# A change to a kernel

A Trainium2 kernel in Tile. Each change is traced through the code before it is run; then its result is given, and at the end why.

## The inputs

From the reference program:

~~~python
D_MODEL = 2048
BATCH = 1
SEQ = 256
DEPTH = 1
ATT_HEADS = 16
ATT_KV_HEADS = 2
HEAD_DIM = 64
ATT_WIDTH = ATT_HEADS * HEAD_DIM
KV_WIDTH = ATT_KV_HEADS * HEAD_DIM
GROUP = ATT_HEADS // ATT_KV_HEADS
WINDOW = 128
BLOCK = 128
ROT_DIM = HEAD_DIM // 4
ROPE_THETA = 500000.0
HG_HEADS = 8
HG_EXPAND = 128
HG_HEAD_V = 128
HG_F_WIDTH = HG_HEADS * HG_EXPAND
HG_V_WIDTH = HG_HEADS * HG_HEAD_V
CHUNK = 64
N_LB = DEPTH + 1
FFN_HIDDEN = ((8 * D_MODEL // 3 + 255) // 256) * 256
N_MOD = 6
IN_COLS = ATT_WIDTH + 2 * KV_WIDTH + 2 * HG_F_WIDTH + 2 * HG_V_WIDTH + 2 * D_MODEL
EPS = 1e-6
PLE_DIM = 256
ATT_HEAD_DIM = 64
ATT_WIDTH_2 = D_MODEL // 2
ATT_HEADS_2 = ATT_WIDTH_2 // ATT_HEAD_DIM
BAND_CHUNKS = 9
MAX_REL_DIST = 256
GLA_HEADS = 4
GLA_WIDTH = D_MODEL // 2
GLA_DV = GLA_WIDTH // GLA_HEADS
GLA_KEY_WIDTH = GLA_WIDTH // 2
GLA_DK = GLA_KEY_WIDTH // GLA_HEADS
GLA_GATE_RANK = 16
GLA_GATE_TAU = 16.0
MIX_WIDTH = ATT_WIDTH_2 + GLA_WIDTH
D_FF = 5632
CONV_WIDTH = 3
def setup_inputs(seed=0):
    out = dict(first_inputs(seed))
    for name, value in second_inputs(seed + 1).items():
        if name != "x":
            out[name + "_2"] = value
    return out
def setup_inputs(seed=0):
    import zlib
    import numpy as np
    out = dict(_drawn_inputs(seed))
    spreads = {}
    factors = {'attn_sinks': 2.68,
     'hg_lower_bounds': 3.502,
     'gla_norm_w_2': 3.563,
     'b_ffn_conv_2': 4.668,
     'norm_ple_w_2': 27.221,
     'att_rel_bias_2': 3.854}
    for name, (base, spread) in spreads.items():
        noise = np.random.default_rng([zlib.crc32(name.encode()), seed]).standard_normal(out[name].shape)
        drawn = base * np.exp(spread * noise) if base else spread * noise
        out[name] = __import__('jax').numpy.asarray(drawn.astype(out[name].dtype))
    for name, factor in factors.items():
        out[name] = (out[name] * factor).astype(out[name].dtype)
    return out
~~~

## The kernel

This version passes the check below. Parts that the changes do not touch are left out, as marked.

~~~python
from contextlib import ExitStack
import numpy as np
import concourse.bass as bass
import concourse.tile as tile
from concourse import mybir
F32 = mybir.dt.float32
F32R = mybir.dt.float32r
I32 = mybir.dt.int32
U8 = mybir.dt.uint8
AF = mybir.ActivationFunctionType
ALU = mybir.AluOpType
AX = mybir.AxisListType
PSUM = bass.MemoryType.PSUM
D = 2048
T = 256
# ... lines 16 to 22 stand in the diff
def _ffn(name, w_up, w_down):
    out = []
    for pi, (t0, nt) in enumerate(PARTS):
        for i in range(nt // 2):
            c = 128 * (t0 + 2 * i)
            out.append((f"{name}u{t0 // 2 + i}", w_up, _r(c, 256) + _r(FF + c, 256), _r(0, KD), "A"))
        for j in range(4):
            out.append((f"{name}d{pi}_{j}", w_down, _r(512 * j, 512), _r(t0, nt), "A"))
    return out
def _groups():
    g = []
    al = _r(0, KD)
    def w1(name, c, n, form="A"):
        g.append((name, "w_in", _r(c, n), al, form))
    w1("st", 2304, 1024, "S")
    g[-1][2].extend(_r(3328, 1024))
    w1("q0", 0, 512)
    w1("q1", 512, 512)
    w1("kv", 1024, 256)
    w1("qh0", 1280, 512, "C")
    w1("qh1", 1792, 512, "C")
    for j in range(4):
        w1(f"ga{j}", 5376 + 512 * j, 512, "C")
        g.append((f"ya{j}", "w_attn_proj", _r(512 * j, 512), _r(0, 8), "C"))
    w1("g0", 4352, 512, "C")
    w1("g1", 4864, 512, "C")
    for j in range(4):
        w1(f"gh{j}", 7424 + 512 * j, 512, "C")
        g.append((f"yh{j}", "w_hgrn_proj", _r(512 * j, 512), _r(0, 8), "C"))
    for j in range(4):
        g.append((f"o{j}", "w_out", _r(512 * j, 512), al, "A"))
    for j in range(4):
        g.append((f"pp{j}", "w_ple_proj_2", _r(512 * j, 512), _r(0, 2), "C"))
    g += _ffn("f", "w_ffn_in", "w_ffn_out")
    def w2(name, c, n, form="A"):
        g.append((name, "w_in_2", _r(c, n), al, form))
    w2("kg", 3584, 512)
    w2("qg", 3072, 512)
    w2("lr", 6144, 128)
    w2("vg0", 4096, 512, "B")
    w2("vg1", 4608, 512, "B")
    for j in range(2):
        w2(f"ka{j}", 1024 + 512 * j, 512)
        w2(f"qa{j}", 512 * j, 512)
        w2(f"va{j}", 2048 + 512 * j, 512, "B")
    w2("rg0", 5120, 512)
    w2("rg1", 5632, 512)
    for j in range(4):
        g.append((f"p{j}", "w_out_2", _r(512 * j, 512), _r(0, 4) + _r(8, 8) + _r(4, 4), "A"))
    g += _ffn("s", "w_ffn_up_2", "w_ffn_down_2")
    for j in range(4):
        g.append((f"pg{j}", "w_ple_gate_2", _r(512 * j, 512), al, "A"))
    return g
def _half_units():
    hus = []
    for gi, (name, w, cols, kts, form) in enumerate(_groups()):
        if form == "S":
            for kt in kts:
                for h in range(2):
                    hus.append((gi, [kt], (1024 * h, 1024 * h + 1024), kt == 0, kt == KD - 1))
            continue
        nk = 1024 // len(cols)
        for a in range(0, len(kts), nk):
            hus.append((gi, kts[a:a + nk], (0, len(cols)), a == 0, a + nk >= len(kts)))
    return hus
def _pack_weights(inputs):
# ... lines 89 to 91 left out
    for i, (gi, kts, rng, _, _) in enumerate(hus):
        name, w, cols, _, _ = groups[gi]
        cols = cols[rng[0]:rng[1]]
# ... lines 95 to 107 left out
        for j, kt in enumerate(kts):
# ... lines 109 to 122 left out
NV = _o
LEVELS = (1, 2, 4, 8, 16, 32)
def _consts():
# ... lines 126 to 128 left out
    ones = np.ones((128, 128), np.float32)
# ... lines 130 to 137 left out
    band = np.where((rel >= 0) & (rel < 128), 0.0, NEG).astype(np.float32)
# ... lines 139 to 147 left out
    cf = np.concatenate([ident, ones, rot, swap, band, small], axis=1)
# ... lines 149 to 157 left out
    cu = np.concatenate([x.astype(np.int32) for x in masks], axis=1)
    return cf, cu
NCF = 128 * 4 + 256 + 8
NCU = 128 * 6 + 256 + 256
def _pack(inputs):
    a = {k: np.asarray(v) for k, v in inputs.items()}
    vec = np.empty((128, NV), np.float32)
    for n, c in _VECS:
        v = a[n].reshape(-1, 128)
        vec[:, _VOFF[n]:_VOFF[n] + c] = v.T
    ada = np.ascontiguousarray(a["w_ada"][0].T).reshape(96, 128, 2048)
    xT = np.ascontiguousarray(a["x"][0].T.reshape(KD, 128, T).transpose(1, 0, 2))
    pT = np.ascontiguousarray(a["p_2"][0, 0].T.reshape(2, 128, T).transpose(1, 0, 2))
    cf, cu = _consts()
    return {
        "x": xT, "p": pT, "c": a["c"].reshape(1, D), "pos": a["positions"].reshape(1, T),
        "ada": ada, "w": _pack_weights(a), "vec": vec,
        "sink": a["attn_sinks"].reshape(1, 16), "bias": a["att_rel_bias_2"][0],
        "gup": a["w_gla_gate_up_2"][0], "cf": cf, "cu": cu,
    }
_SHAPES = {
    "x": (128, KD, T), "p": (128, 2, T), "c": (1, D), "pos": (1, T), "ada": (96, 128, 2048),
    "w": (len(_half_units()) // 2, 128, 2048), "vec": (128, NV), "sink": (1, 16),
    "bias": (16, 513), "gup": (16, 512), "cf": (128, NCF), "cu": (128, NCU),
}
class Tiles:
    def __init__(self, model, name, width, dt=F32):
        self.model, self.name, self.width, self.dt = model, name, width, dt
        self.per = 1024 // width
        self.slots = {}
    def __getitem__(self, kt):
        i = kt // self.per
        if i not in self.slots:
            self.slots[i] = self.model.slot(self.name, self.dt).rearrange("p (k c) -> p k c", c=self.width)
        return self.slots[i][:, kt % self.per, :]
class Model:
    def __init__(self, ctx, tc, ins, out, dbg=None):
# ... lines 195 to 203 stand in the diff
        self.pst = pool("pst", 6, space=PSUM)
        self.pmi = pool("pmi", 2, space=PSUM)
        self.n = 0
        self.bgq = []
        self.active = []
# ... lines 209 to 211 left out
    def nm(self, s):
        self.n += 1
        return f"{s}_{self.n}"
    def t(self, tag="t", shape=(128, 256), dt=F32, **k):
        return self.tp.tile(list(shape), dt, tag=tag, name=self.nm(tag), **k)
    def m(self, tag, shape, dt=F32, bufs=1):
        return self.mp.tile(list(shape), dt, tag=tag, name=self.nm(tag), bufs=bufs)
    def slot(self, name, dt=F32):
        return self.s4.tile([128, 1024], dt, tag="s4", name=self.nm(name))
    def f32s(self, name):
        return Tiles(self, name, 256)
    def hls(self, name):
        return Tiles(self, name, 512, F32R)
    def misc(self):
        return self.pmi.tile([128, 512], F32, tag="mi", name=self.nm("mi"))
    def act(self, out, in_, func=AF.Copy, **k):
        self.nc.scalar.activation(out=out, in_=in_, func=func, **k)
    def tt(self, out, a, b, op):
        self.nc.vector.tensor_tensor(out=out, in0=a, in1=b, op=op)
    def add(self, out, a, b):
        self.tt(out, a, b, ALU.add)
    def mul(self, out, a, b):
        self.tt(out, a, b, ALU.mult)
# ... lines 235 to 243 left out
    def mm(self, out, lhsT, rhs, start=True, stop=True):
        self.nc.tensor.matmul(out, lhsT, rhs, start=start, stop=stop, skip_group_check=True)
    def vcol(self, name, i):
        o = _VOFF[name] + i
        return self.vec[:, o:o + 1]
    def vcols(self, name, i, n):
        o = _VOFF[name] + i
        return self.vec[:, o:o + n]
    def split(self, dst, kt, src):
        d = dst[kt]
        self.act(d[:, 0:256], src)
        self.sub(d[:, 256:512], src, d[:, 0:256].bitcast(F32))
    def lin(self, ps, out=None):
        lo = self.t("lo", bufs=2)
        self.act(lo, ps[:, 256:512])
        if out is None:
            out = self.t()
        self.add(out, ps[:, 0:256], lo)
        return out
    def rstd_from(self, ps, dim, out):
# ... lines 264 to 295 stand in the diff
        self.cu = self.cst.tile([128, NCU], U8, name="cu")
        self.ST = [self.cst.tile([128, 256], F32, name=f"ST{i}") for i in range(2)]
# ... lines 298 to 311 stand in the diff
        self.groups, self.hus = _groups(), _half_units()
        self.gidx = {g[0]: i for i, g in enumerate(self.groups)}
        gstart = {}
        for i, h in enumerate(self.hus):
            if h[2]:
                gstart[self.groups[h[0]][0]] = i
        at = {}
        def spread(units, a, b):
            for n, u in enumerate(units):
# ... lines 321 to 361 stand in the diff
        self.sub(lo, r, hi.bitcast(F32))
# ... lines 363 to 375 stand in the diff
            self.sp += 1
            self.load_ahead()
    def do_mm(self, i):
        gi, kts, rng, first, last = self.hus[i]
        name, _, cols, allk, form = self.groups[gi]
        nc_ = rng[1] - rng[0]
        hi, lo = self.conv.pop(i)
        hi = hi.rearrange("p (k c) -> p k c", c=nc_)
        lo = lo.rearrange("p (k c) -> p k c", c=nc_)
        if form == "S":
            sub = [("C", 0, 8)] if rng[0] == 0 else [("B", 0, 2), ("B", 512, 2)]
        else:
            sub = [(form, 0, nc_ // 128 if form != "B" else 2)]
        if first:
            gps = []
            for f, c0, nb in sub:
# ... lines 392 to 395 left out
                else:
                    gps += [self.bank(misc=(form == "S" and c0 == 512)) for _ in range(nb)]
            if form == "S" and rng[0]:
# ... lines 399 to 401 left out
        bank = self.gps2 if form == "S" and rng[0] else self.gps
        rt = self.rhs
        n = 0
        for f, c0, nb in sub:
            for b in range(nb):
                ps = bank[n]
                n += 1
                for j, kt in enumerate(kts):
                    st = first and j == 0
                    en = last and j == len(kts) - 1
                    xt = rt[kt]
                    if f == "B":
                        xh, xl = xt[:, 128 * b:128 * b + 128], xt[:, 256 + 128 * b:384 + 128 * b]
                        self.mm(ps, xh, hi[:, j, c0:c0 + 512], st, False)
                        self.mm(ps, xh, lo[:, j, c0:c0 + 512], False, False)
                        self.mm(ps, xl, hi[:, j, c0:c0 + 512], False, en)
                        continue
                    wh, wl = hi[:, j, 128 * b:128 * b + 128], lo[:, j, 128 * b:128 * b + 128]
                    if f == "A":
                        self.mm(ps, wh, xt, st, False)
                        self.mm(ps[:, 0:256], wl, xt[:, 0:256], False, en)
                    else:
                        self.mm(ps, wh, xt[:, 0:256], st and b % 2 == 0, False)
                        self.mm(ps, wh, xt[:, 256:512], False, False)
                        self.mm(ps, wl, xt[:, 0:256], False, en)
    def bank(self, misc=False):
        if misc:
            return self.misc()
        return self.pst.tile([128, 512], F32, tag="st", name=self.nm("st"))
    def later(self, d, fn, *a):
        self.pending.append([d, lambda: fn(*a)])
    def bg_step(self):
# ... lines 434 to 440 left out
        while self.bgq:
            kind = self.bgq[0][0]
            stag = {"att": 2, "hgrn": 8, "gla": 3, "misc": 99}[kind]
            if any(a[0] == kind and a[2] < stag for a in self.active):
                break
            self.active.append(self.bgq.pop(0) + [0])
# ... lines 447 to 452 left out
    def ensure(self, cond):
        while not cond():
            assert self.bgq or self.active or self.pending
            self.bg_step()
    def bg_drain(self):
        self.ensure(lambda: not (self.bgq or self.active or self.pending))
# ... lines 459 to 478 stand in the diff
            self.bg_step()
        self.finish()
    def before(self, name):
        pre = name.rstrip("0123456789_")
        if pre in ("q", "kv", "qh", "ga", "g", "gh", "fu", "su", "kg", "qg", "lr", "vg", "ka", "qa", "va", "rg", "pg"):
# ... lines 484 to 487 left out
            self.rhs = self.attn
        elif name == "g1":
            self.ensure(lambda: self.hg_done >= 8)
        elif pre == "yh":
# ... lines 492 to 499 stand in the diff
        elif pre in ("fd", "sd"):
            self.rhs = self.hid
        elif name == "kg":
            self.post_ffn()
            self.rhs = self.h
        elif name == "rg0":
            pass
        elif name == "p0":
            self.ensure(lambda: self.att2_done == 8)
            self.rhs = self.yhl
        elif name == "su0" or name == "pg0":
            self.h = self.hn
            self.rhs = self.h
    def after(self, name, ps):
        pre = name.rstrip("0123456789_")
        getattr(self, "af_" + pre)(name[len(pre):], ps)
    def square_to(self, acc, src, first):
        if first:
            self.act(acc, src, AF.Square)
        else:
            sq = self.t()
            self.act(sq, src, AF.Square)
            self.add(acc, acc, sq)
    def col_sum(self, acc):
        r = self.misc()
        self.mm(r[:, 0:256], self.ones, acc)
        return r[:, 0:256]
    def first_sums(self):
        sq = [self.slot("sq") for _ in range(2)]
        for i in range(4):
            src = self.xt.slots[i].rearrange("p k c -> p (k c)")
            if i < 2:
                self.act(sq[i], src, AF.Square)
            else:
                w = self.slot("sq")
                self.act(w, src, AF.Square)
                self.add(sq[i - 2], sq[i - 2], w)
        self.add(sq[0], sq[0], sq[1])
        self.add(sq[0][:, 0:512], sq[0][:, 0:512], sq[0][:, 512:1024])
# ... lines 539 to 547 stand in the diff
        G = self.G[:, kt:kt + 1]
        self.stt(G, self.mod[:, 16 + kt:17 + kt], 1.0, self.vcol("g_pre_mix", kt), ALU.add, ALU.mult)
        self.norm_tile(kt, G, self.mod[:, kt:kt + 1])
    def norm_tile(self, kt, G, shift):
        n = self.t()
        self.mul(n, self.x(kt), self.rstd)
        d = self.h[kt]
        self.act(d[:, 0:256], n, AF.Identity, scale=G, bias=shift)
        h = self.t()
        self.act(h, n, AF.Identity, scale=G, bias=shift)
        self.sub(d[:, 256:512], h, d[:, 0:256].bitcast(F32))
    def lower_bounds(self):
# ... lines 560 to 567 left out
        self.add(w[:, 0, :], w[:, 1, :], w[:, 2, :])
        self.nc.vector.reciprocal(w[:, 0, :], w[:, 0, :])
        self.mul(self.lb, w[:, 1, :], w[:, 0, :])
        self.ts(self.omlb, self.lb, -1.0, ALU.mult, 1.0, ALU.add)
    def rope_tables(self):
        pi = self.t(dt=I32)
        self.nc.sync.dma_start(pi, self.ins["pos"].to_broadcast([128, T]))
        rr = self.m("k1", (128, 256), bufs=5)
        pf, ang, fr = self.t("sum", bufs=4), self.t("sum", bufs=4), self.t("sum", bufs=4)
        ahi = self.m("X", (128, 256), F32R, bufs=4)
        self.nc.vector.tensor_copy(pf, pi)
        self.ts(ang, pf, self.invf, ALU.mult)
# ... lines 580 to 583 left out
        cs, rem = [], inv2pi
        for _ in range(4):
# ... lines 586 to 588 left out
            cs.append(float(c))
            rem -= c
        magic = 1.5 * 2.0 ** 23
        terms = [(ahi.bitcast(F32), cs[0]), (ahi.bitcast(F32), cs[1]), (alo, cs[0]),
                 (ahi.bitcast(F32), cs[2]), (alo, cs[1]), (ahi.bitcast(F32), cs[3]), (alo, cs[2])]
        acc = None
        def frac(dst, v):
            k = self.t()
            self.ts(k, v, magic, ALU.add)
            self.ts(k, k, magic, ALU.subtract)
            self.sub(dst, v, k)
        for n, (a, c) in enumerate(terms):
            yield
            v = self.t()
            self.ts(v, a, c, ALU.mult)
            frac(fr if n else rr, v)
            if n:
                self.add(rr, rr, fr)
        yield
        frac(rr, rr)
        self.cos = self.m("k1", (128, 256), bufs=5)
        self.sin = self.m("k1", (128, 256), bufs=5)
        lim = 3.1415925
        w = self.t()
        self.ts(w, rr, 6.283185307179586, ALU.mult)
        self.ts(w, w, lim, ALU.min, -lim, ALU.max)
        self.act(self.sin, w, AF.Sin)
        yield
        v = self.t()
        self.ts(v, rr, 0.25, ALU.add)
        frac(rr, v)
        self.ts(w, rr, 6.283185307179586, ALU.mult)
        self.ts(w, w, lim, ALU.min, -lim, ALU.max)
        self.act(w, w, AF.Sin)
        self.ts(self.cos, w, self.rm, ALU.mult, self.rm1, ALU.add)
        self.rope_ready = True
    def rope(self, src, dst):
        r = self.misc()
        self.mm(r[:, 0:256], self.rot, src)
# ... lines 628 to 630 left out
        self.mul(b, src, self.cos)
        self.add(dst, a, b)
    def af_q(self, rest, ps):
# ... lines 634 to 640 left out
        for b in range(4):
            q = self.qT[4 * j + b]
            self.later(1 + b, self.rope, q, q)
    def af_kv(self, rest, ps):
        self.kr = [self.m("k1", (128, 256), bufs=5) for _ in range(2)]
        self.vn = self.m("k1", (128, 256), bufs=5).rearrange("p (a b) -> p a b", a=2)
# ... lines 647 to 654 left out
        def g():
            r = self.misc()
            self.mm(r[:, 0:256], self.swap, self.kr[0])
# ... lines 658 to 661 left out
        self.later(1, f)
        self.later(2, g)
    def softmax_max(self, mx, nh, sink=None):
# ... lines 665 to 670 left out
        self.ts(w[:, 0, :], mx, -1.0, ALU.mult)
        return w
    def softmax_exp(self, lm, w, nh, sink=None):
        if sink is not None:
            self.act(w[:, 1, :], w[:, 1, :], AF.Exp)
        for h in range(nh):
            for t in range(2):
                sl = lm[:, h, 0:256] if t == 0 else lm[:, h, 256:384]
                c = 2 * h + t
                self.act(sl, sl, AF.Exp, bias=w[:, 0, c:c + 1], accum_out=w[:, 2, c:c + 1])
    def softmax_den(self, w, sink=None):
        if sink is not None:
            self.add(w[:, 2, :], w[:, 2, :], w[:, 1, :])
        self.nc.vector.reciprocal(w[:, 3, :], w[:, 2, :])
    def p_transpose(self, P):
        PT = self.m("PT", (128, 2, 384))
        for e in range(2):
            r = self.misc()
            for a in range(3):
                self.nc.tensor.transpose(r[:, 128 * a:128 * a + 128], P[:, e, 128 * a:128 * a + 128], self.ident)
            self.act(PT[:, e, :], r[:, 0:384])
# ... lines 692 to 703 stand in the diff
        lm = self.m("lm", (128, 2, 384), bufs=2)
        mx = self.m("mx", (128, 4), bufs=2)
        sink = self.sink[:, 2 * i:2 * i + 2]
        ttr = self.nc.vector.tensor_tensor_reduce
        for e in range(2):
# ... lines 709 to 712 left out
            self.mm(r[:, 0:256], q[:, 128:256], kk)
            self.mm(r[:, 256:384], q[:, 0:128], kk[:, 0:128], False)
            ttr(lm[:, e, 0:256], r[:, 0:256], self.band, 0.125, -3.0e38, ALU.add, ALU.max, mx[:, 2 * e:2 * e + 1])
            ttr(lm[:, e, 256:384], r[:, 256:384], self.band[:, 128:256], 0.125, -3.0e38, ALU.add, ALU.max,
                mx[:, 2 * e + 1:2 * e + 2])
        w = self.softmax_max(mx, 2, sink)
        yield
        self.softmax_exp(lm, w, 2, sink)
        yield
# ... lines 722 to 726 left out
        yield
        PT = self.p_transpose(lm)
        yield
        def vfun(e, tt):
            g = (2 * i + e) // 8
            return self.vn[:, tt, 64 * g:64 * g + 64]
        self.pv(PT, vfun, self.attn[i])
        self.att_done += 1
        if self.dbg and i == 7:
            for n in range(4):
                self.dbg(f"attn{n}", self.attn.slots[n])
# ... lines 738 to 743 stand in the diff
            for tt in range(2):
                self.act(self.iv[j][:, tt, :], self.gps2[2 * j + tt])
        self.lower_bounds()
        self.rope_ready = False
        self.bgq.append(["misc", self.rope_tables()])
# ... lines 749 to 755 left out
    def hgrn(self, h):
# ... lines 757 to 760 left out
        self.act(F, sig, AF.Identity, scale=self.omlb[:, h:h + 1], bias=self.lb[:, h:h + 1])
        self.mul(X[:, 0:256], q, F)
        self.act(X[:, 256:512], F, AF.Identity, scale=-1.0, bias=self.one)
        def ap(tile_, off, dims):
            b = tile_[:, off:off + 1]
            return bass.AP(tensor=b.tensor, offset=b.offset, ap=[list(b.ap[0])] + dims)
        def up(X, F, m):
            n = 256 // (2 * m)
            Y = self.m("X", (128, 512), bufs=4) if m < 32 else self.m("X64", (128, 512))
            self.tt(ap(Y, m, [[256 - m, 2], [2 * m, n], [1, m]]), ap(X, m, [[256 - m, 2], [2 * m, n], [1, m]]),
                    ap(F, 0, [[1, 2], [2, n], [0, m]]), ALU.mult)
# ... lines 772 to 776 left out
        def score(r, off, X, m):
            for p in range(2):
                rhs = X[:, 128 * p:128 * p + 128].rearrange("p (b two m) -> p b two m", two=2, m=m)[:, :, 1, :]
                self.mm(r[:, off + 64 * p:off + 64 * p + 64], X[:, 256 + 128 * p:384 + 128 * p], rhs,
                        off == 0 and p == 0)
        def put(r, off, m):
            li = LEVELS.index(m)
            self.nc.vector.copy_predicated(
                ST.rearrange("p (b two m) -> p b two m", two=2, m=m)[:, :, 1, :],
                self.cu[:, 128 * li:128 * li + 128].rearrange("p (b m) -> p b m", m=m),
# ... lines 787 to 789 left out
        yield
# ... lines 791 to 793 left out
        for p in range(2):
            self.mm(r[:, 256 + 128 * p:384 + 128 * p], X1[:, 256 + 128 * p:384 + 128 * p],
# ... lines 796 to 800 left out
        self.nc.vector.copy_predicated(ST, self.cu[:, 768:1024], r[:, 256:512])
        yield
# ... lines 803 to 809 left out
        yield
# ... lines 811 to 816 left out
        yield
# ... lines 818 to 837 left out
        for c in range(1, 4):
            self.mm(o[:, 64 * c:64 * c + 64], S[:, c - 1, :], X64[:, 64 * c:64 * c + 64], False, c == 3)
# ... lines 840 to 843 left out
        yield
        r = self.misc()
        self.mm(r[:, 0:256], self.ones, sq)
        rs = self.m("F1", (128, 256))
        self.act(rs, r[:, 0:256], AF.Sqrt, scale=1.0 / 128, bias=self.eps)
        yield
        self.nc.vector.reciprocal(rs, rs)
        self.mul(osb, osb, rs)
        if self.dbg and h == 7:
            for n in range(2):
                self.dbg(f"oh{n}", self.fT.slots[n])
# ... lines 855 to 866 left out
    def af_g(self, rest, ps):
# ... lines 868 to 870 left out
        for b in range(4):
            g = self.t("sum", bufs=4)
            self.act(g, ps[b], AF.Sigmoid)
            self.later(2 + b // 2, self.hg_out, 4 * j + b, g)
    def hg_out(self, h, g):
        self.stt(g, self.fT[h], self.vcol("hg_norm", 0), g, ALU.mult, ALU.mult)
        self.split(self.ohl, h, g)
    def af_yh(self, rest, ps):
# ... lines 879 to 881 left out
        for b in range(4):
            w = self.t("sum", bufs=4)
            self.mul(w, ps[b], self.sg[b])
            def f(w=w, kt=4 * j + b):
                self.add(w, w, self.mg[kt])
                self.split(self.mhl, kt, w)
            self.later(1 + b // 2, f)
    def af_o(self, rest, ps):
        j = int(rest)
        if j == 0:
            self.ys = self.f32s("y")
            self.acc = self.m("k1", (128, 256), bufs=5)
        for b in range(4):
# ... lines 895 to 897 left out
            if j == 3:
                self.square_to(self.acc, y, False)
            else:
                self.later(2, self.square_to, self.acc, y, kt == 0)
    def residual(self, gate0, gname, kts):
        if kts[0] == 0:
            self.gg = self.m("gg", (128, 16))
            self.mul(self.gg, self.mod[:, gate0:gate0 + 16], self.vcols(gname, 0, 16))
        for kt in kts:
            w = self.t()
            self.mul(w, self.ys[kt], self.rstd)
            self.stt(self.x(kt), w, self.gg[:, kt:kt + 1], self.x(kt), ALU.mult, ALU.add)
    def pre_ple(self):
        self.pT = self.m("lm", (128, 2, 256), bufs=2)
        self.nc.sync.dma_start(self.pT, self.ins["p"])
# ... lines 913 to 919 stand in the diff
            self.rstd_from(self.col_sum(self.acc), D, self.rstd)
        st = self.slot("pps").rearrange("p (k t) -> p k t", k=4)
        for b in range(4):
            self.act(st[:, b, :], ps[b])
        self.nc.sync.dma_start(self.scr[j].rearrange("p (k t) -> p k t", k=4), st)
    def pre_ffn(self):
        self.G = self.m("G", (128, 16))
        self.stt(self.G, self.mod[:, 64:80], 1.0, self.vcols("g_pre_ffn", 0, 16), ALU.add, ALU.mult)
        r = self.misc()
        for kt in range(KD):
# ... lines 930 to 932 left out
            self.mm(r[:, 0:256], self.ones, sq, kt == 0, kt == KD - 1)
        if self.dbg:
            for i in range(4):
                self.dbg(f"x1_{i}", self.xt.slots[i])
        self.rstd_from(r[:, 0:256], D, self.rstd)
        self.h = self.hls("h")
        ntile = lambda kt: self.norm_tile(kt, self.G[:, kt:kt + 1], self.mod[:, 48 + kt:49 + kt])
        for kt in range(4):
            ntile(kt)
        for kt in range(4, KD):
            self.later(kt // 2 - 1, ntile, kt)
    def hid_put(self, tile_i, src):
        self.split(self.hid, tile_i, src)
    def af_fu(self, rest, ps):
        i = int(rest)
        if 2 * i in [p[0] for p in PARTS]:
# ... lines 949 to 957 left out
            for b in range(2):
                self.hid_put(2 * i + b, ss[b])
        self.later(1, f)
        self.later(2, g)
    def af_fd(self, rest, ps):
# ... lines 963 to 971 stand in the diff
            if pi == 0:
                self.lin(ps[b], y)
                continue
            s = self.lin(ps[b], self.t("sum", bufs=4))
            if end:
                self.add(y, y, s)
# ... lines 978 to 984 stand in the diff
        self.new_h()
        def tile_(kt):
            self.residual(80, "g_post_ffn", [kt])
            self.h_tile("norm_mix_w_2", kt)
        for kt in range(4):
            tile_(kt)
        for kt in range(4, KD):
            self.later(kt // 2 - 1, tile_, kt)
        for kt in range(KD):
            self.later(8 + kt // 2, self.x_square, kt)
        self.later(17, self.x_rstd)
        self.later(18, self.rstd_natural)
        self.h = self.hn
        if self.dbg:
            self.later(18, lambda: [self.dbg(f"x2_{i}", self.xt.slots[i]) for i in range(4)])
    def new_h(self):
        self.hn = self.hls("h")
    def h_tile(self, gname, kt):
        d, g = self.hn[kt], self.vcol(gname, kt)
        self.act(d[:, 0:256], self.x(kt), AF.Copy, scale=g)
        self.stt(d[:, 256:512], self.x(kt), g, d[:, 0:256].bitcast(F32), ALU.mult, ALU.subtract)
    def x_square(self, kt):
        if kt == 0:
            self.acc = self.m("k1", (128, 256), bufs=5)
        self.square_to(self.acc, self.x(kt), kt == 0)
    def x_rstd(self):
        self.rstd_from(self.col_sum(self.acc), D, self.rstd)
# ... lines 1012 to 1016 left out
    def rmul(self, out, s, scale=None):
        if scale is None:
            self.mul(out, s, self.rstd)
        else:
            self.stt(out, s, scale, self.rstd, ALU.mult, ALU.mult)
    def linr(self, ps, out, scale=None, d=1):
        s = self.lin(ps, self.t("sum", bufs=4))
        self.later(d, self.rmul, out, s, scale)
    def af_kg(self, rest, ps):
        self.gup = self.slot("gup")[0:16, 0:512]
        self.nc.sync.dma_start(self.gup, self.ins["gup"])
        self.qg, self.kg = self.f32s("qg"), self.f32s("kg")
        for b in range(4):
            k = self.kg[b]
            self.lin(ps[b], k)
            self.later(12, self.rmul, k, k)
    def af_qg(self, rest, ps):
        for b in range(4):
            q = self.qg[b]
            self.lin(ps[b], q)
            self.later(4, self.rmul, q, q, 128.0 ** -0.5)
    def af_lr(self, rest, ps):
        self.glr = self.m("k1", (128, 256), bufs=5)
        self.lin(ps[0], self.glr)
        self.later(4, self.rmul, self.glr, self.glr)
    def af_vg(self, rest, ps):
# ... lines 1043 to 1046 left out
        self.vg.append(self.slot("vg").rearrange("p (a c) -> p a c", a=2))
# ... lines 1048 to 1050 left out
    def gla(self, h):
# ... lines 1052 to 1054 left out
        self.mm(r[:, 0:256], self.gup[:, 128 * h:128 * h + 128], self.glr[0:16, :])
        bc = self.vcol("b_gla_gate_2", h)
# ... lines 1057 to 1061 left out
        self.act(b, b, AF.Ln, bias=self.one)
        yield
        self.sub(ls, ls, b)
        for c in range(4):
            self.nc.vector.tensor_tensor_scan(b[:, 64 * c:64 * c + 64], self.ones[:, 0:64], ls[:, 64 * c:64 * c + 64],
                                              0.0, ALU.mult, ALU.add)
        b4 = b.rearrange("p (c t) -> p c t", c=4)
        self.tt(ls.rearrange("p (c t) -> p c t", c=4), b4[:, :, 63:64].to_broadcast([128, 4, 64]), b4, ALU.subtract)
        yield
# ... lines 1071 to 1074 left out
        yield
# ... lines 1076 to 1082 left out
        yield
        r = self.misc()
        for p in range(2):
            self.mm(r[:, 128 * p:128 * p + 128], X[:, 128 * p:128 * p + 128], Y[:, 128 * p:128 * p + 128], p == 0)
# ... lines 1087 to 1091 left out
        self.nc.vector.copy_predicated(ST, self.cu[:, 1024:1280], r[:, 0:256])
        yield
        S = self.slot("Sg")[:, 0:768].rearrange("p (a b) -> p a b", a=3)
# ... lines 1095 to 1097 left out
        self.mm(ra[:, 0:256], ke[0:64, 0:128], vs[0:64, 0, :])
        self.mm(rb[:, 0:256], ke[64:128, 0:128], vs[64:128, 0, :])
        self.mm(ra[:, 256:512], ke[0:64, 128:256], vs[0:64, 1, :], False)
        self.nc.vector.tensor_copy(S[:, 0, :], ra[:, 0:256])
        self.stt(S[:, 1, :], S[:, 0, :], dec[:, 1:2], rb[:, 0:256], ALU.mult, ALU.add)
        self.stt(S[:, 2, :], S[:, 1, :], dec[:, 2:3], ra[:, 256:512], ALU.mult, ALU.add)
        yield
        o = self.misc()
        for e in range(2):
            for p in range(2):
                self.mm(o[:, 256 * e + 128 * p:256 * e + 128 * p + 128], vs[:, p, 128 * e:128 * e + 128],
                        ST[:, 128 * p:128 * p + 128], e == 0 and p == 0, False)
            for c in range(1, 4):
                self.mm(o[:, 256 * e + 64 * c:256 * e + 64 * c + 64], S[:, c - 1, 128 * e:128 * e + 128],
# ... lines 1112 to 1116 left out
        yield
        r = self.misc()
        self.mm(r[:, 0:256], self.ones, sq[:, 0:256], True, False)
        self.mm(r[:, 0:256], self.ones, sq[:, 256:512], False, True)
        rs = self.m("F1", (128, 256))
        self.act(rs, r[:, 0:256], AF.Sqrt, scale=1.0 / 256, bias=self.eps)
        yield
# ... lines 1124 to 1126 left out
        if self.dbg and h == 3:
            for n in range(2):
                self.dbg(f"og{n}", self.og.slots[n])
# ... lines 1130 to 1135 left out
        self.qa = self.f32s("qa")
        for b in range(4):
            self.linr(ps[b], self.qa[b], 0.125)
    def af_va(self, rest, ps):
        j = int(rest)
# ... lines 1141 to 1162 stand in the diff
            q = qt[64 * e:64 * e + 64, :]
            self.mm(r[:, 0:256], q[:, 128:256], kk)
            self.mm(r[:, 256:384], q[:, 0:128], kk[:, 128:256], False)
            ttr(lm[:, e, 0:256], r[:, 0:256], bias[e], 1.0, -3.0e38, ALU.add, ALU.max, mx[:, 2 * e:2 * e + 1])
# ... lines 1167 to 1172 stand in the diff
        self.softmax_den(w)
        P = self.slot("P")[:, 0:768].rearrange("p (a b) -> p a b", a=2)
        for e in range(2):
            self.act(P[:, e, 255::-1], lm[:, e, 0:256], AF.Copy, scale=w[:, 3, 2 * e:2 * e + 1])
            self.act(P[:, e, 383:255:-1], lm[:, e, 256:384], AF.Copy, scale=w[:, 3, 2 * e + 1:2 * e + 2])
        yield
        PT = self.p_transpose(P)
        yield
        def vfun(e, tt):
            c = 64 * (2 * i + e)
            return va[:, tt, c:c + 64]
        self.pv(PT, vfun, self.yhl[4 * j + i])
        self.att2_done += 1
        if self.dbg and self.att2_done == 8:
            for n in range(4):
                self.dbg(f"ya2_{n}", self.yhl.slots[n])
    def af_rg(self, rest, ps):
# ... lines 1190 to 1192 left out
        for b in range(4):
            kt = 4 * j + b
            s = self.lin(ps[b], self.t("sum", bufs=4))
            self.later(1, self.rmul, s, s)
            self.later(2, self.act, s, s, AF.Silu)
            self.later(3, self.gla_out, kt, s)
    def gla_out(self, kt, s):
        self.stt(s, self.og[kt], self.vcol("gla_norm_w_2", kt % 2), s, ALU.mult, ALU.mult)
        self.split(self.yhl, 8 + kt, s)
    def x_tile(self, kt, s, gname):
        self.add(self.x(kt), self.x(kt), s)
        self.later(1, self.h_tile, gname, kt)
        self.later(2 + kt % 4, self.x_square, kt)
    def af_p(self, rest, ps):
# ... lines 1207 to 1209 left out
        for b in range(4):
            kt = 4 * j + b
            s = self.lin(ps[b], self.t("sum", bufs=4))
            self.later(1, self.x_tile, kt, s, "norm_ffn_w_2")
        if j == 3:
            self.later(7, self.x_rstd)
            if self.dbg:
                self.later(7, lambda: [self.dbg(f"x3_{i}", self.xt.slots[i]) for i in range(4)])
    def af_su(self, rest, ps):
        i = int(rest)
        if 2 * i in [p[0] for p in PARTS]:
# ... lines 1221 to 1224 left out
        def tap(c, o):
            self.stt(aa[c], us[c][:, o:o + 256], self.vcol("w_ffn_conv_2", 88 * o + bi[c]), aa[c], ALU.mult, ALU.add)
        def w1():
            for c in range(4):
                u = self.m("X", (128, 512), bufs=4)[:, 0:258]
                us.append(u)
                self.nc.gpsimd.memset(u[:, 0:2], 0.0)
                self.rmul(u[:, 2:258], ss[c])
        def w2():
            for c in range(4):
                a = self.t("sg", bufs=4)
                aa.append(a)
                self.act(a, us[c][:, 2:258], AF.Identity, scale=self.vcol("w_ffn_conv_2", 176 + bi[c]),
                         bias=self.vcol("b_ffn_conv_2", bi[c]))
        def w3():
# ... lines 1240 to 1242 left out
        def w4():
# ... lines 1244 to 1246 left out
                tap(c, 1)
                tap(c, 0)
        def w5():
            for b in range(2):
                self.mul(aa[b], aa[b], aa[2 + b])
        def w6():
            for b in range(2):
                self.hid_put(2 * i + b, aa[b])
        for d, f in enumerate((w1, w2, w3, w4, w5, w6)):
# ... lines 1256 to 1262 stand in the diff
                self.pps[4 * a]
                self.nc.sync.dma_start(self.pps.slots[a], self.scr[a].rearrange("p (k t) -> p k t", k=4))
# ... lines 1265 to 1275 stand in the diff
    def af_pg(self, rest, ps):
        j = int(rest)
        ss = [self.lin(ps[b], self.t("sum", bufs=4)) for b in range(4)]
        def w1():
            for b in range(4):
                self.rmul(ss[b], ss[b])
                self.act(ss[b], ss[b], AF.Sigmoid)
        def w2():
            for b in range(4):
                kt = 4 * j + b
                self.mul(ss[b], ss[b], self.pps[kt])
                self.add(self.x(kt), self.x(kt), ss[b])
        def w3():
            if j == 0:
                self.acc = self.m("k1", (128, 256), bufs=5)
            for b in range(4):
                kt = 4 * j + b
                self.square_to(self.acc, self.x(kt), kt == 0)
        for d, f in enumerate((w1, w2, w3)):
            self.later(d + 1, f)
    def finish(self):
        self.bg_drain()
        self.x_rstd()
        for i in range(4):
            for kt in range(4 * i, 4 * i + 4):
                x = self.x(kt)
                self.stt(x, x, self.vcol("final_norm_w_2", kt), self.rstd, ALU.mult, ALU.mult)
            self.nc.sync.dma_start(self.out[:, 4 * i:4 * i + 4, :], self.xt.slots[i])
def build(tc, ins, out, dbg=None):
    with ExitStack() as ctx:
        ctx.enter_context(tc.manual_schedule())
        Model(ctx, tc, ins, out, dbg).run()
def kernel(**inputs):
# ... lines 1309 to 1312 left out
    for name, a in _pack(inputs).items():
        arrays[f"in_{name}_dram"] = a
        args[name] = nc.dram_tensor(f"in_{name}_dram", a.shape, mybir.dt.from_np(a.dtype), kind="ExternalInput").ap()
    out = nc.dram_tensor("out_0_dram", (128, KD, T), F32, kind="ExternalOutput").ap()
# ... lines 1317 to 1321 left out
~~~

## The check

Each version is built for the chip and then run in the instruction-level simulator with its race detector on. The run must end, and the outputs must be finite and agree with the reference within bounds. A version can fail by a data race, a semaphore race, a deadlock, NaN or inf, wrong values, a read of memory that it has not written, or a refusal by the build. The simulator fills memory that was never written with NaN and refuses most reads of bytes that still belong to an earlier tile. Tile gives a tile its slot at its first write; tiles of one tag take their slots in the order in which the code first writes them, while other ready work may be reordered; a deadlock over slots is found when the kernel is built.

## Change 1, to the kernel above

~~~diff
--- before.py
+++ after.py
@@ -16,7 +16,7 @@
 KD = D // 128
 FF = 5632
 EPS = 1e-6
-PARTS = ((0, 16), (16, 16), (32, 12))
+PARTS = ((0, 12), (12, 12), (24, 10), (34, 10))
 NEG = -1.0e30
 def _r(a, n):
     return list(range(a, a + n))
@@ -195,9 +195,9 @@
         self.tc, self.nc, self.ins, self.out, self.dbg = tc, tc.nc, ins, out, dbg
         pool = lambda name, bufs, **k: ctx.enter_context(tc.tile_pool(name=name, bufs=bufs, **k))
         self.cst = pool("cst", 1)
-        self.s4 = pool("s4", 26)
+        self.s4 = pool("s4", 24)
         self.rawp = pool("raw", 3)
-        self.cv = pool("cv", 3)
+        self.cv = pool("cv", 4)
         self.tp = pool("tp", 6)
         self.dram = ctx.enter_context(tc.tile_pool(name="dram", bufs=1, space=bass.MemoryType.DRAM))
         self.mp = pool("mp", 1)
@@ -264,32 +264,35 @@
         sq = self.t()
         self.act(sq, ps, AF.Sqrt, scale=1.0 / dim, bias=self.eps)
         self.nc.vector.reciprocal(out, sq)
-    def make_crow(self):
+    def make_crow(self, c1):
         self.crow = [self.slot("crow") for _ in range(2)]
-        c1 = self.slot("c1")
         for i in range(2):
-            self.nc.sync.dma_start(c1[0:1, :], self.ins["c"][:, 1024 * i:1024 * i + 1024])
             for j in range(2):
                 r = self.misc()
-                self.mm(r, self.ones[0:1, :], c1[0:1, 512 * j:512 * j + 512])
+                self.mm(r, self.ones[0:1, :], c1[i][0:1, 512 * j:512 * j + 512])
                 self.act(self.crow[i][:, 512 * j:512 * j + 512], r)
+    def load_x(self):
+        self.xt = self.f32s("x")
+        for i in range(4):
+            self.xt[4 * i]
+            self.nc.sync.dma_start(self.xt.slots[i], self.ins["x"][:, 4 * i:4 * i + 4, :])
     def setup(self):
         nc, ins = self.nc, self.ins
+        c1 = self.slot("c1"), self.slot("c1")
+        for i in range(2):
+            nc.sync.dma_start(c1[i][0:1, :], ins["c"][:, 1024 * i:1024 * i + 1024])
         cf = self.cst.tile([128, NCF], F32, name="cf")
         self.cf = cf
         nc.sync.dma_start(cf, ins["cf"])
-        self.xt = self.f32s("x")
-        for i in range(4):
-            self.xt[4 * i]
-            nc.sync.dma_start(self.xt.slots[i], ins["x"][:, 4 * i:4 * i + 4, :])
         self.vec = self.cst.tile([128, NV], F32, name="vec")
+        nc.sync.dma_start(self.vec, ins["vec"])
         self.ident, self.ones = cf[:, 0:128], cf[:, 128:256]
         self.rot, self.swap, self.band = cf[:, 256:384], cf[:, 384:512], cf[:, 512:768]
         self.invf, self.rm, self.rm1 = cf[:, 768:769], cf[:, 769:770], cf[:, 770:771]
         self.eps, self.one = cf[:, 771:772], cf[:, 772:773]
-        self.make_crow()
-        nc.sync.dma_start(self.vec, ins["vec"])
         self.load_ahead()
+        self.load_x()
+        self.make_crow(c1)
         self.mod = self.cst.tile([128, 96], F32, name="mod")
         self.rstd = self.cst.tile([128, 256], F32, name="rstd")
         self.rnat = self.cst.tile([128, 2], F32, name="rnat")
@@ -298,14 +301,13 @@
         self.scr = self.dram.tile([4, 128, 1024], F32, name="scr")
     def setup_late(self):
         nc, ins = self.nc, self.ins
+        self.cui = [self.slot("cu", I32)[:, 0:NCU // 2] for _ in range(2)]
         for i in range(2):
-            cu = self.slot("cu", I32)[:, 0:NCU // 2]
-            nc.sync.dma_start(cu, ins["cu"][:, NCU // 2 * i:NCU // 2 * (i + 1)])
-            nc.vector.tensor_copy(self.cu[:, NCU // 2 * i:NCU // 2 * (i + 1)], cu)
+            nc.sync.dma_start(self.cui[i], ins["cu"][:, NCU // 2 * i:NCU // 2 * (i + 1)])
         self.sink = self.cst.tile([128, 16], F32, name="sink")
         nc.sync.dma_start(self.sink, ins["sink"].to_broadcast([128, 16]))
         for s in self.ST:
-            nc.vector.memset(s, 0.0)
+            nc.gpsimd.memset(s, 0.0)
     def x(self, kt):
         return self.xt[kt]
     def plan(self):
@@ -321,41 +323,57 @@
                 i = a + (b - a) * n // len(units)
                 at.setdefault(i, []).append(u)
         for kt in range(KD):
-            at[2 * kt] = [kt, 16 + kt]
+            at[2 * kt] = [kt, 16 + kt, -1 - kt]
         nb = gstart["pp0"] - 8
         spread(_r(32, 48), gstart["q0"], nb)
         spread(_r(80, 16), gstart["fu0"], gstart["fu7"])
         self.seq = []
         for i in range(len(self.hus)):
             for u in at.get(i, []):
-                self.seq.append(("a", u))
+                self.seq.append(("a", u) if u >= 0 else ("t", -1 - u))
             self.seq.append(("h", i))
         self.loads = []
         for kind, i in self.seq:
             if kind == "a":
                 self.loads.append((kind, i))
-            elif i % 2 == 0:
+            elif kind == "h" and i % 2 == 0:
                 self.loads.append((kind, i // 2))
-        self.lp = self.ld_done = self.sp = 0
+        self.lp = self.early = self.flying = self.sp = 0
         self.raw, self.conv = {}, {}
         self.cv_done = 0
         self.hd = {}
-    def load_ahead(self, n=3):
-        while self.lp < len(self.loads) and self.lp < self.ld_done + n:
+    def load_ahead(self):
+        while self.lp < len(self.loads):
             kind, i = self.loads[self.lp]
-            r = self.rawp.tile([128, 2048], F32, tag="raw", name=self.nm("raw"))
-            self.nc.sync.dma_start(r, self.ins["ada" if kind == "a" else "w"][i])
+            early = kind == "a" and i < 32
+            if early:
+                if self.early >= 2:
+                    return
+                self.early += 1
+                r = [self.slot("ada") for _ in range(2)]
+                for n in range(2):
+                    self.nc.sync.dma_start(r[n], self.ins["ada"][i, :, 1024 * n:1024 * n + 1024])
+            else:
+                if self.flying >= 3:
+                    return
+                self.flying += 1
+                t = self.rawp.tile([128, 2048], F32, tag="raw", name=self.nm("raw"))
+                self.nc.sync.dma_start(t, self.ins["ada" if kind == "a" else "w"][i])
+                r = [t[:, 0:1024], t[:, 1024:2048]]
             self.raw[(kind, i)] = r
             self.lp += 1
     def do_ada(self, u):
         r = self.raw.pop(("a", u))
         acc = self.m("adac", (128, 1), bufs=4)
         ttr = self.nc.vector.tensor_tensor_reduce
-        ttr(r[:, 0:1024], r[:, 0:1024], self.crow[0], 1.0, self.vcol("b_ada", u), ALU.mult, ALU.add, acc)
-        ttr(r[:, 1024:2048], r[:, 1024:2048], self.crow[1], 1.0, acc, ALU.mult, ALU.add, self.mod[:, u:u + 1])
-        self.ld_done += 1
+        ttr(r[0], r[0], self.crow[0], 1.0, self.vcol("b_ada", u), ALU.mult, ALU.add, acc)
+        ttr(r[1], r[1], self.crow[1], 1.0, acc, ALU.mult, ALU.add, self.mod[:, u:u + 1])
+        if u < 32:
+            self.early -= 1
+        else:
+            self.flying -= 1
     def do_conv(self, i):
-        r = self.raw[("h", i // 2)][:, 1024 * (i % 2):1024 * (i % 2) + 1024]
+        r = self.raw[("h", i // 2)][i % 2]
         hi = self.cv.tile([128, 1024], F32R, tag="hi", name=self.nm("hi"))
         lo = self.cv.tile([128, 1024], F32R, tag="lo", name=self.nm("lo"))
         self.act(hi, r)
@@ -363,13 +381,15 @@
         self.conv[i] = (hi, lo)
         if i % 2:
             self.raw.pop(("h", i // 2))
-            self.ld_done += 1
+            self.flying -= 1
     def convert_to(self, i):
         while self.cv_done <= min(i, len(self.hus) - 1) and self.sp < len(self.seq):
             kind, k = self.seq[self.sp]
             self.load_ahead()
             if kind == "a":
                 self.do_ada(k)
+            elif kind == "t":
+                self.start_tile(k)
             else:
                 self.do_conv(k)
                 self.cv_done = k + 1
@@ -459,20 +479,15 @@
     def run(self):
         self.plan()
         self.setup()
-        self.first_sums()
         for i, (gi, kts, rng, first, last) in enumerate(self.hus):
             self.convert_to(i)
             name, form = self.groups[gi][0], self.groups[gi][4]
             if form == "S":
-                if rng[0] == 0:
-                    self.start_tile(kts[0])
-                    if kts[0] == 1:
-                        self.setup_late()
                 first = first and rng[0] == 0
                 last = last and rng[0] > 0
             if first:
                 self.before(name)
-            self.convert_to(i + 2)
+            self.convert_to(i + 3)
             self.do_mm(i)
             if last:
                 self.after(name, self.gps)
@@ -492,8 +507,11 @@
             self.rhs = self.ohl
         elif name == "o0":
             self.rhs = self.mhl
+        elif name == "o1":
+            self.load_x()
+            self.pre_ple()
         elif name == "pp0":
-            self.pre_ple()
+            self.rhs = self.phl
         elif name == "fu0":
             self.pre_ffn()
             self.rhs = self.h
@@ -539,9 +557,11 @@
         self.x_sum = self.m("k1", (128, 256), bufs=5)
         self.add(self.x_sum, sq[0][:, 0:256], sq[0][:, 256:512])
     def start_tile(self, kt):
+        if kt == 4:
+            self.setup_late()
         if kt == 0:
             self.G = self.m("G", (128, 16))
-            self.convert_to(0)
+            self.first_sums()
             self.rstd_from(self.col_sum(self.x_sum), D, self.rstd)
             self.h = self.hls("h")
             self.rhs = self.h
@@ -692,12 +712,10 @@
         return PT
     def pv(self, PT, vfun, d):
         o = self.misc()
-        for e in range(2):
-            oe = o[64 * e:64 * e + 64]
-            v0, v1 = vfun(e, 0), vfun(e, 1)
-            self.mm(oe[:, 128:256], v0, PT[:, e, 0:128], True, False)
-            self.mm(oe[:, 128:256], v1, PT[:, e, 128:256], False, True)
-            self.mm(oe[:, 0:128], v0, PT[:, e, 256:384], False, True)
+        cols = (slice(128, 256), slice(128, 256), slice(0, 128))
+        for n in range(3):
+            for e in range(2):
+                self.mm(o[64 * e:64 * e + 64, cols[n]], vfun(e, n % 2), PT[:, e, 128 * n:128 * n + 128], n == 0, n > 0)
         self.act(d[:, 0:256], o[:, 0:256])
         self.sub(d[:, 256:512], o[:, 0:256], d[:, 0:256].bitcast(F32))
     def attention1(self, i):
@@ -738,6 +756,8 @@
     def af_st(self, rest, ps):
         self.fT = self.f32s("fT")
         self.iv = [self.slot("iv").rearrange("p (a c) -> p a c", a=2) for _ in range(2)]
+        for i in range(2):
+            self.act(self.cu[:, NCU // 2 * i:NCU // 2 * (i + 1)], self.cui[i])
         for b in range(8):
             self.act(self.fT[b], ps[b], AF.Sigmoid)
         for j in range(2):
@@ -913,7 +933,6 @@
         self.phl = self.hls("phl")
         for kt in range(2):
             self.split(self.phl, kt, self.pT[:, kt, :])
-        self.rhs = self.phl
     def af_pp(self, rest, ps):
         j = int(rest)
         if j == 0:
@@ -963,9 +982,9 @@
         pi, j = map(int, rest.split("_"))
         if pi == 0 and j == 0:
             self.ys = self.f32s("y")
-        if pi == 2 and j == 0:
+        if pi == len(PARTS) - 1 and j == 0:
             self.acc = self.m("k1", (128, 256), bufs=5)
-        end = pi == 2 and j == 3
+        end = pi == len(PARTS) - 1 and j == 3
         for b in range(4):
             kt = 4 * j + b
             y = self.ys[kt]
@@ -978,7 +997,7 @@
                 self.square_to(self.acc, y, False)
             else:
                 self.later(1, self.add, y, y, s)
-                if pi == 2:
+                if pi == len(PARTS) - 1:
                     self.later(2, self.square_to, self.acc, y, kt == 0)
     def post_ffn(self):
         self.rstd_from(self.col_sum(self.acc), D, self.rstd)
@@ -1141,22 +1160,28 @@
         if j == 0:
             self.yhl = self.hls("yhl")
             self.att2_done = 0
+            self.bias = {}
+            self.bias_load(0)
+            self.bias_load(1)
         va = self.slot("va").rearrange("p (a c) -> p a c", a=2)
         for tt in range(2):
             self.act(va[:, tt, :], ps[tt], AF.Copy, scale=self.rnat[:, tt:tt + 1])
         self.bgq += [["att", self.attention2(j, i, self.qa[i], self.ka[i], va)] for i in range(4)]
-    def bias_load(self, h):
-        c = self.m("k1", (128, 256), bufs=5)
+    def bias_load(self, pair):
         src = self.ins["bias"]
-        self.nc.sync.dma_start(c, bass.AP(tensor=src.tensor, offset=src.offset + 513 * h + 129, ap=[[1, 128], [1, 256]]))
-        self.nc.vector.memset(c[0:64, 0:64], NEG)
-        return c
+        cs = []
+        for h in (2 * pair, 2 * pair + 1):
+            c = self.m("k1", (128, 256), bufs=5)
+            self.nc.sync.dma_start(c, bass.AP(tensor=src.tensor, offset=src.offset + 513 * h + 129,
+                                              ap=[[1, 128], [1, 256]]))
+            self.nc.gpsimd.memset(c[0:64, 0:64], NEG)
+            cs.append(c)
+        self.bias[pair] = cs
     def attention2(self, j, i, qt, kt, va):
-        bias = [self.bias_load(8 * j + 2 * i + e) for e in range(2)]
-        yield
         lm = self.m("lm", (128, 2, 384), bufs=2)
         mx = self.m("mx", (128, 4), bufs=2)
         ttr = self.nc.vector.tensor_tensor_reduce
+        bias = self.bias.pop(4 * j + i)
         for e in range(2):
             r = self.misc()
             kk = kt[64 * e:64 * e + 64, :]
@@ -1167,6 +1192,8 @@
             ttr(lm[:, e, 256:384], r[:, 256:384], bias[e][:, 0:128], 1.0, -3.0e38, ALU.add, ALU.max,
                 mx[:, 2 * e + 1:2 * e + 2])
         w = self.softmax_max(mx, 2)
+        if 4 * j + i + 2 < 8:
+            self.bias_load(4 * j + i + 2)
         yield
         self.softmax_exp(lm, w, 2)
         yield
@@ -1256,7 +1283,7 @@
             self.later(d + 1, f)
     def af_sd(self, rest, ps):
         pi, j = map(int, rest.split("_"))
-        if pi == 2 and j == 0:
+        if pi == len(PARTS) - 1 and j == 0:
             self.new_h()
             self.pps = self.f32s("pp")
             for a in range(4):
@@ -1265,11 +1292,11 @@
         for b in range(4):
             kt = 4 * j + b
             s = self.lin(ps[b], self.t("sum", bufs=4))
-            if pi == 2:
+            if pi == len(PARTS) - 1:
                 self.later(1, self.x_tile, kt, s, "norm_ple_w_2")
             else:
                 self.later(1, self.add, self.x(kt), self.x(kt), s)
-        if pi == 2 and j == 3:
+        if pi == len(PARTS) - 1 and j == 3:
             self.later(7, self.x_rstd)
             if self.dbg:
                 self.later(7, lambda: [self.dbg(f"x4_{i}", self.xt.slots[i]) for i in range(4)])
~~~

### Trace

1. The hunks, in order.
- `PARTS` becomes four parts: 12, 12, 10 and 10 tiles.
- Pools: `s4` 26 to 24, `cv` 3 to 4.
- `make_crow(c1)`, `load_x` and `setup`: the c row goes into two slots, and loads are reordered.
- `setup_late`: `cui` slots are kept, and ST is cleared on gpsimd.
- `plan`, `load_ahead`, `do_ada`: entries ("t", kt), early ada in s4 slots, counters `early` and `flying`.
- `convert_to`: start tiles run there; `run` looks ahead by 3.
- `before`: `load_x` and `pre_ple` at o1, `rhs = phl` at pp0.
- `start_tile`, `pv` order, `af_st` mask copy.
- `af_fd`, `af_sd`: last part by `len(PARTS) - 1`.
- Bias loads move ahead by two pairs in tag k1, with a gpsimd memset.

2. Pool bytes. Two s4 slots fewer is 8 KiB less per partition. One more buffer for `hi` and for `lo`, 4 KiB each, is 8 KiB more. The sum is unchanged. Before `do_mm(i)`, units i to i+3 are converted: four live, four buffers.

3. Loads. The sequence begins a0, a16, t0, h0, h1, a1, a17, t1. The first call loads a0 and a16 (early = 2), then weight tile 0 (flying = 1), and stops at a1. After `do_ada(0)` a1 is loaded; after `do_ada(16)` a17 and weight tile 1. Loads follow the order of use, so when an item is due all earlier ones are consumed and its counter is below the limit. In a middle trip, t7 follows a7 and a23, so `mod` columns 7 and 23 are written. At t15 the early loads end. `-1 - kt` is -1 for kt 0, so `u >= 0` separates the kinds.

4. Does a start tile need a misc bank while gps2 holds both? `col_sum` runs only in t0, inside `convert_to(0)`. The two misc banks of gps2 are first written in `do_mm(1)`. Later start tiles run `norm_tile`, and t4 also `setup_late`; neither takes a bank. The two uses stay apart.

5. s4 count. Early: x 4, crow 2, ada 4, h 8, cui 2 make 20. First FFN, part 0 down: h 8, x 4, hid 6, ys 4, and crow 2, since ada 95 comes just before fu7, now in part 1. That is at most 24 of 24, with no excess. At gh3: h 8, ohl 4, mg 1, mhl 6, crow 2 make 21, with x released until `load_x`. Some lines that take slots in the second mixer are left out; the printed ones give no excess.

6. Is x read between t15 and o1? The printed readers are the start tiles, then the residual after the o groups. `load_x` at o1 refills new slots first. `pre_ple` no longer sets `rhs`, so o1 keeps mhl, and pp0 sets phl. Nothing reads an empty x.

7. `pv`. n = 0 starts both halves at columns 128:256; n = 1 accumulates there; n = 2 writes columns 0:128 without a start. Does the start for e = 1 clear the bits of e = 0? The Trainium skill's page on PSUM states that the clear covers the bank over the 32-partition quadrants written. Partitions 0-63 and 64-127 share none, so the sum at n = 1 is kept, and columns 0:128 find clear bits and overwrite. The values are the same.

8. Masks. `cui` is loaded at t4, and ScalarE copies 2 × 640 int32 columns into `cu` in `af_st`, before hgrn reads them. The gpsimd memsets touch SBUF only, which that engine may write.

9. Bias. Pairs 0 and 1 take four of the five k1 buffers at va0. Pair p is popped, both halves are read, then p + 2 is loaded into the freed buffers. Pair 4 is loaded by attention 2, before the second group of four. The last load is pair 7, by pair 5. Every pop finds its entry.

10. `PARTS` and indices. Up groups are 0-5, 6-11, 12-16, 17-21. Starts 0, 12, 24, 34 are even, so two-tile slots align. Down groups have 512 columns and nk = 2: 6, 6, 5, 5 half units. The total stays 88, so weight pairs stay even.

11. When is the last hid tile of a part written against its first read? First FFN: `self.later(2, g)` writes it. `run` calls `after`, then `bg_step`, in one iteration. Two steps are over before down unit 1 is issued; with five units the last pair is read in unit 4. In time.

12. Second FFN: `for d, f in enumerate((w1, w2, w3, w4, w5, w6))` with `self.later(d + 1, f)` gives w6, the one with `hid_put(2 * i + b, aa[b])`, a delay of 6. Take su16, the last group of part 2, tiles 32 and 33. Its iteration: `do_mm`, `after`, `bg_step` number 1. Then sd2_0 unit 0 (tiles 24, 25), step 2; unit 1 (26, 27), step 3; unit 2 (28, 29), step 4; unit 3 (30, 31), step 5; unit 4 reads `rt[32]` and `rt[33]`. Only five steps have run; w6 is due at the sixth, after unit 4's matmuls are emitted.

13. Does anything call the steps earlier? `before` for sd is only `self.rhs = self.hid`, without an `ensure`. The body of `bg_step` that counts `pending` is partly left out. The passing code bounds it: its shortest part had 12 tiles, six units, so the last pair was read in unit 5 after exactly six steps, just enough for delay 6. A count firing at five steps would make `later(1)` run with no step at all. `self.h` tiles with delay `kt // 2 - 1` fit the plain count too.

14. Consequence. Unit 4 asks `hid[32]`, which makes a new slot tile (index 16) that no instruction has written; w6 writes it afterwards. Program order puts the read first, so Tile has no earlier write to wait for. The read takes unwritten bytes or an older tile's. Part 3 repeats it: su21 writes tiles 42 and 43, sd3_0 reads them in unit 4. Parts 0 and 1 have six units and are just in time.

15. The remaining delays in `af_sd`: `x_tile` 1 plus `x_square` up to 5 make 6, before `x_rstd` at 7. That closes.

16. Weighing: the early read of hid tiles 32 and 33 is fixed by emission order, so it holds on every schedule; the `s4` pool, at most 24 of 24, is only a possible fault. The forecast is a read of memory not yet written, in the second FFN's third part, with the uncertainty lying in the hidden lines of `bg_step`.

Verdict before the run: it reads memory that it has not written, or goes out of bounds (chance of passing: 7 in 100).

### Result

The version read memory that it had not written, or went out of bounds.

~~~text
RuntimeError: Attempt to read data for sbuf tensor hid_4271_24003 (id: 3698) accessed memory that's potentially conflicting with
  - hid_3563_20119 (line 220, 
~~~

## Trying a fix

Steps 12 to 14 found it: the message's `hid_4271` fits the tile read too early and `hid_3563` the older tile whose bytes it meets; the message is cut after line 220. The repair brings `hid_put` to delay 5, serving both ten-tile parts without undoing `PARTS`.

~~~diff
--- before.py
+++ after.py
@@ -1277,8 +1277,6 @@
             for b in range(2):
                 self.mul(aa[b], aa[b], aa[2 + b])
-        def w6():
-            for b in range(2):
                 self.hid_put(2 * i + b, aa[b])
-        for d, f in enumerate((w1, w2, w3, w4, w5, w6)):
+        for d, f in enumerate((w1, w2, w3, w4, w5)):
             self.later(d + 1, f)
     def af_sd(self, rest, ps):
~~~

With `hid_put` in `w5`, the last pair of a ten-tile part is written at step 5, after unit 3 and before unit 4 reads it. Twelve-tile parts gain one step. The product still precedes the split, and no tile is added. The margin is exact, resting on the step count that twelve tiles passed with. A later fault, or wrong values from the interleaved starts in `pv` or the bias buffers, could still have been hidden. Chance of passing: 77 in 100.

The patched version passed the check.

The run confirms the cure: with `hid_put` inside `w5`, the build and the simulated run are clean, though the patched version was not run on a chip. The write now precedes the read in program order, so Tile makes the read wait for it. It gives up the separate stage between product and split, and nothing of the change's aims. The margin stays exact: `before` still has no `ensure` for sd, so an eight-tile part would need an `ensure` there or a still shorter delay.

## Why change 1 failed

The deciding rule is in the code: emission order fixes what a read sees, and no wait on a later write is made. Before the change the twelve-tile minimum in `PARTS` protected these lines, with six units and so six steps before the last pair was read. A chip would be harmed too (not run): the matmuls come before the write in the program and would multiply stale data.

The trace in hindsight. Steps 12 and 14 decided it, and they hold. Step 13 inferred the step count from the passing code, because the counting lines of `bg_step` are left out; the patched version, which brings the `hid_put` of the second FFN from delay 6 to 5 and passes, supports it. The message settles the alternative left open in step 14: the bytes were an older `hid` tile's. The second, only possible fault, the `s4` pool of step 5, stands unchanged in the patched version, which builds and runs, so that doubt is closed. Step 5 also left lines that take slots in the second mixer uncounted; the pass covers those. Step 3 said too much in one sentence: a later ada entry can fall between the two half units of one weight tile, which is then not yet consumed and still counted in `flying`. That is one of three, so the entry's load is not held back and the conclusion of step 3 stands.

To carry over. When a change shortens the groups that consume tiles written by delayed work, count the steps between the last producer and the unit that reads its tile, for each shortened part and each delay.
